# A change to a kernel

A Trainium2 kernel in Tile for eight cores. Each change is traced through the code before it is run; then its result is given, and at the end why.

## The inputs

From the reference program:

~~~python
D_MODEL = 1024
BATCH = 1
SEQ = 1024
DEPTH = 1
CTX_LEN = 256
GRID_W = 64
D_MIX = D_MODEL
D_LRU = D_MIX // 2
LRU_BLOCKS = 8
LRU_BLOCK_W = D_LRU // LRU_BLOCKS
CONV_W = 4
LRU_C = 8.0
GLA_HEADS = 4
D_GLA_V = D_MIX - D_LRU
D_GLA_K = D_GLA_V // 2
GLA_DK = D_GLA_K // GLA_HEADS
GLA_DV = D_GLA_V // GLA_HEADS
GATE_RANK = 16
GATE_TAU = 16.0
GLA_CHUNK = 64
N_EXPERTS = 32
TOP_K = 4
D_EXPERT = D_MODEL
SWIGLU_LIMIT = 7.0
SWIGLU_ALPHA = 1.702
MOE_BLOCK = 128
N_MOD = 6
DEEPNORM_ALPHA = (2.0 * DEPTH) ** 0.25
DEEPNORM_BETA = (8.0 * DEPTH) ** -0.25
LN_EPS = 1e-5
RMS_EPS = 1e-6
SPLIT_SIZES = (D_LRU, D_LRU, D_GLA_K, D_GLA_K, D_GLA_V, D_GLA_V, GATE_RANK)
D_IN = sum(SPLIT_SIZES)
SPLIT_POINTS = tuple(sum(SPLIT_SIZES[:i + 1]) for i in range(len(SPLIT_SIZES) - 1))
kernel_name = "hymba_rglru_gla_moe_dit_layer"
f32 = jnp.float32
~~~

The reference program's inputs, by name, type and shape, before any split over the cores:

~~~text
x: bfloat16 [1, 1024, 1024]
c: bfloat16 [1, 1024]
ctx: bfloat16 [1, 256, 1024]
c_ctx: bfloat16 [1024]
w_ada: bfloat16 [1, 1024, 6144]
b_ada: bfloat16 [1, 6144]
w_in: bfloat16 [1, 1024, 2576]
conv_w: bfloat16 [1, 4, 512]
conv_b: bfloat16 [1, 512]
lru_wa: bfloat16 [1, 2, 8, 64, 64]
lru_ba: bfloat16 [1, 2, 512]
lru_wx: bfloat16 [1, 2, 8, 64, 64]
lru_bx: bfloat16 [1, 2, 512]
lru_lam: bfloat16 [1, 2, 512]
gla_wa: bfloat16 [1, 2, 16, 256]
gla_ba: bfloat16 [1, 2, 256]
gla_norm_g: bfloat16 [1, 512]
w_out: bfloat16 [1, 1024, 1024]
ln1_g: bfloat16 [1, 1024]
ln1_b: bfloat16 [1, 1024]
w_router: bfloat16 [1, 1024, 32]
b_router: bfloat16 [1, 32]
w_gate: bfloat16 [1, 32, 1024, 1024]
b_gate: bfloat16 [1, 32, 1024]
w_up: bfloat16 [1, 32, 1024, 1024]
b_up: bfloat16 [1, 32, 1024]
w_down: bfloat16 [1, 32, 1024, 1024]
b_down: bfloat16 [1, 32, 1024]
ln2_g: bfloat16 [1, 1024]
ln2_b: bfloat16 [1, 1024]
~~~

## The kernel

This version passes the check below. Parts that the changes do not touch are left out, as marked.

~~~python
from contextlib import ExitStack
import concourse.bass as bass
from concourse import mybir
from concourse.masks import make_identity
BF = mybir.dt.bfloat16
F32 = mybir.dt.float32
F16 = mybir.dt.float16
I32 = mybir.dt.int32
U32 = mybir.dt.uint32
A = mybir.AluOpType
AF = mybir.ActivationFunctionType
AX = mybir.AxisListType
ALPHA = 2.0 ** 0.25
GROUPS = [list(range(8))]
ALL = ("core_a", "core_b", "hbm")
def input_shard_spec():
    return {
        "w_ada": (None, None, ALL),
        "b_ada": (None, ALL),
        "conv_w": (None, None, ALL),
        "conv_b": (None, ALL),
        "lru_wa": (None, None, ALL, None, None),
# ... lines 23 to 34 left out
def kernel(tc, ins, outs):
    nc = tc.nc
    V, S, G, T, SY = nc.vector, nc.scalar, nc.gpsimd, nc.tensor, nc.sync
    ET = mybir.EngineType
    es = ExitStack()
    arena = es.enter_context(tc.sbuf_pool(name="arena", bufs=1))
    per = es.enter_context(tc.sbuf_pool(name="per", bufs=1))
    dram = es.enter_context(tc.tile_pool(name="dram", bufs=1, space=bass.MemoryType.DRAM))
    names = {}
    def at(off, shape, dt, name):
        names[name] = names.get(name, 0) + 1
        return arena.tile(shape, dt, name="%s_%d" % (name, names[name]), offset=off)
    SLOT = [65536 + 16384 * i for i in range(7)]
# ... lines 48 to 50 left out
    pp = ps.enter_context(tc.psum_pool(name="pp", bufs=4))
    pt = ps.enter_context(tc.psum_pool(name="pt", bufs=2))
    pz = ps.enter_context(tc.psum_pool(name="pz", bufs=2))
    crow = per.tile([16, 128], BF, name="crow")
    S.dma_start(out=crow[0:8, :], in_=ins["c"][0, :].rearrange("(k p) -> k p", p=128))
    S.dma_start(out=crow[8:16, :], in_=ins["c_ctx"][:].rearrange("(k p) -> k p", p=128))
    sm = per.tile([128, 6], BF, name="sm")
# ... lines 58 to 61 left out
        SY.dma_start(out=wada[:, 2 * q:2 * q + 2, :], in_=wav[:, 2 * q:2 * q + 2, :])
# ... lines 63 to 71 left out
        SY.dma_start(out=wq[:, :, o:o + 64], in_=w_in[:, bass.ds(off, 64)].rearrange("(k p) n -> p k n", p=128))
    SY.dma_start(out=wq[:, :, 256:272], in_=w_in[:, 2560:2576].rearrange("(k p) n -> p k n", p=128))
    xraw = [at(SLOT[3] + 4096 * j, [128, 2, 1024], BF, "xraw") for j in range(5)]
    def loadx(eng, j):
        src = ins["x"][0, 256 * j:256 * j + 256, :] if j < 4 else ins["ctx"][0]
        eng.dma_start(out=xraw[j][:], in_=src.rearrange("(j p) n -> p j n", p=128))
    loadx(SY, 0)
    loadx(SY, 1)
    convw = per.tile([64, 4], BF, name="convw")
    SY.dma_start(out=convw[:], in_=ins["conv_w"][0].rearrange("t c -> c t"), allow_slow_non_contiguous=True)
    gw = per.tile([33, 2, 64], BF, name="gw")
    V.memset(gw[:], 0.0)
    wrx = per.tile([128, 2, 128], BF, name="wrx")
    V.memset(wrx[:], 0.0)
    SY.dma_start(out=gw[0:16], in_=ins["gla_wa"][0].rearrange("d r k -> r d k"))
    SY.dma_start(out=gw[32:33], in_=ins["gla_ba"][0:1])
    for d in range(2):
        SY.dma_start(out=sm[64 * d:64 * d + 64, 0:1], in_=ins["conv_b"][0:1, :].rearrange("o c -> c o"))
    SY.dma_start(out=sm[:, 1:2], in_=ins["lru_ba"][0].rearrange("d (c o) -> (d c) o", o=1))
    SY.dma_start(out=sm[:, 2:3], in_=ins["lru_bx"][0].rearrange("d (c o) -> (d c) o", o=1))
# ... lines 92 to 94 left out
    xown = per.tile([128, 1024], BF, name="xown")
    SY.dma_start(out=xown[:], in_=ins["x"][0, bass.ds(pid * 128, 128), :])
    gnb = per.tile([128, 512], BF, name="gnb")
    SY.dma_start(out=gnb[:], in_=ins["gla_norm_g"][0:1, :].broadcast_to([128, 512]))
    bgr = per.tile([64, 128], BF, name="bgr")
    SY.dma_start(out=bgr[0:32, :], in_=ins["b_gate"][0].rearrange("e (k p) -> (e k) p", p=128))
    SY.dma_start(out=bgr[32:64, :], in_=ins["b_up"][0].rearrange("e (k p) -> (e k) p", p=128))
    wrt = per.tile([128, 8, 32], BF, name="wrt")
    SY.dma_start(out=wrt[:], in_=ins["w_router"][0].rearrange("(k p) n -> p k n", p=128))
    bro = per.tile([1, 32], BF, name="bro")
    SY.dma_start(out=bro[:], in_=ins["b_router"][0:1, :])
    idb = per.tile([128, 128], BF, name="idb")
    make_identity(nc, idb[:])
    epsc = per.tile([128, 6], F32, name="epsc")
    for i, v in enumerate((1e-5, 1e-6, -2.0794415416798357, 1.0)):
        V.memset(epsc[:, i:i + 1], v)
    part_i = per.tile([128, 1], I32, name="part_i")
# ... lines 112 to 114 left out
    idf = per.tile([128, 128], F32, name="idf")
    V.tensor_copy(idf[:], idb[:])
    onesb = per.tile([128, 128], BF, name="onesb")
    V.memset(onesb[:], 1.0)
    cps = pt.tile([128, 16], BF, name="cps", tag="tr")
    T.transpose(cps[:], crow[:], idb[0:16, 0:16])
    cst = per.tile([128, 3, 16], F32, name="cst")
# ... lines 122 to 124 left out
    sil = per.tile([128, 2, 8], BF, name="sil")
    V.tensor_tensor(sil[:].rearrange("p v k -> p (v k)"), cst[:, 0, :], cst[:, 2, :], A.mult)
    aps = [pp.tile([128, 512], F32, name="ap%d" % i, tag="pp") for i in range(2)]
# ... lines 128 to 132 left out
    rv = per.tile([128, 8, 4, 4], BF, name="rv")
    G.memset(rv[:], 1.0)
    smk = per.tile([128, 20, 64], BF, name="smk")
    G.memset(smk[:], 1.0)
    G.memset(smk[:, :, 0:1], 0.0)
    part_f = per.tile([128, 1], F32, name="part_f")
    V.tensor_copy(part_f[:], part_i[:])
    iota_h = per.tile([128, 1152], F16, name="iota_h")
    V.tensor_copy(iota_h[:], iota_i[:])
    trash = per.tile([128, 2, 3], F32, name="trash")
# ... lines 143 to 145 left out
    tri = per.tile([128, 128], BF, name="tri")
    V.tensor_scalar(tri[:], iota_i[:, 0:128], part_f[:], None, A.is_ge)
    jrev = per.tile([128, 128], BF, name="jrev")
    prev_ = per.tile([128, 1], F32, name="prev_")
    V.tensor_scalar(prev_[:], part_f[:], -1.0, 127.0, A.mult, A.add)
    V.tensor_scalar(jrev[:], iota_i[:, 0:128], prev_[:], None, A.is_equal)
    m0 = per.tile([128, 128], BF, name="m0")
    V.tensor_copy(m0[:], tri[:])
    V.memset(m0[0:64, 64:128], 0)
    ahi = per.tile([128, 2, 128], BF, name="ahi")
# ... lines 156 to 159 left out
    sel = per.tile([16, 8, 128], BF, name="sel")
# ... lines 161 to 182 left out
    sp = per.tile([128, 4], F32, name="sp")
    S.preload_act_table_set("natural_log_exp_and_others")
    smf = per.tile([128, 6], F32, name="smf")
# ... lines 186 to 190 left out
    kh = per.tile([128, 2], F32, name="kh")
# ... lines 192 to 195 left out
    def xtrans(j):
        c0 = 256 + 256 * j if j < 4 else 0
        for h in range(2):
            tp = pt.tile([128, 8, 128], BF, name="tp", tag="tr")
            for k in range(8):
                T.transpose(tp[:, k, :], xraw[j][:, h, 128 * k:128 * k + 128], idb[:])
            dst = xT[:, :, c0 + 128 * h:c0 + 128 * h + 128]
            if h and j != 3:
                S.copy(dst, tp[:])
            else:
                V.tensor_copy(dst, tp[:])
# ... lines 207 to 213 left out
    mcp = pz.tile([128, 6, 16], F32, name="mcp", tag="pz")
    for j in range(6):
        T.transpose(mcp[:, j, :], modall[:, j * 128:j * 128 + 128], idf[0:16, 0:16])
    modb = per.tile([16, 768], BF, name="modb")
    G.tensor_copy(modb[:], modall[:])
    mcol = per.tile([128, 16, 2], F32, name="mcol")
# ... lines 220 to 222 left out
    scf = per.tile([128, 8, 2], F32, name="scf")
    V.tensor_scalar(scf[:], mcol[:, 8:16, :], 1.0, None, A.add)
    shb = per.tile([128, 8, 2], BF, name="shb")
# ... lines 226 to 232 left out
    pb = per.tile([128, 3, 2], F32, name="pb")
    def pbias(b, o, m):
        bp = pt.tile([128, 2], F32, name="bp", tag="tr")
        for k in range(8):
            T.matmul(bp[0:m, :], wq[:, k, o:o + m], shb[:, k, :], start=(k == 0), stop=(k == 7))
        V.tensor_copy(pb[0:m, b, :], bp[0:m, :])
    sink = dram.tile([2, 8], F32, name="sink")
    SY.dma_start(out=sink[0:1], in_=modall[0:1, 0:8])
    wg = at(SLOT[1], [128, 8, 1024], BF, "wg")
    for q in range(2):
        SY.dma_start(out=wg[:, 4 * q:4 * q + 4, 0:512], in_=w_in[512 * q:512 * q + 512, 512:1024].rearrange("(k p) n -> p k n", p=128))
        SY.dma_start(out=wg[:, 4 * q:4 * q + 4, 512:1024], in_=w_in[512 * q:512 * q + 512, 2048:2560].rearrange("(k p) n -> p k n", p=128))
    wo = at(SLOT[2], [128, 8, 1024], BF, "wo")
    for q in range(2):
        for h in range(2):
            SY.dma_start(out=wo[64 * h:64 * h + 64, 4 * q:4 * q + 4, :], in_=ins["w_out"][0, 512 * h + 256 * q:512 * h + 256 * q + 256, :].rearrange("(r p) n -> p r n", p=64))
    def load(i, chunks=8, slot=None):
        n = ("w_gate", "w_up", "w_down")[i % 3]
        w_ = at(SLOT[(3, 4, 5, 6, 0, 1, 2, 3, 4, 5, 6, 0)[i] if slot is None else slot], [128, 8, 1024], BF, "we")
        src = ins[n][0, i // 3].rearrange("(k p) n -> p k n", p=128)
        c = 8 // chunks
        for q in range(chunks):
            SY.dma_start(out=w_[:, c * q:c * q + c, :], in_=src[:, c * q:c * q + c, :])
        return w_
    WE = [load(i) for i in range(3)]
    yacc = [dram.tile([1408, 512], BF, name="yacc%d" % hf) for hf in range(2)]
    zero = per.tile([128, 512], BF, name="zero")
    G.memset(zero[:], 0.0)
    for hf in range(2):
        SY.dma_start(out=yacc[hf][0:1024, :].rearrange("(p a) n -> p a n", p=128), in_=zero[:].unsqueeze(1).broadcast_to([128, 8, 512]))
    def drow(n, off):
        t = at(off, [128, 1024], BF, n + "_b")
        SY.dma_start(out=t[:], in_=ins[n][0:1, :].broadcast_to([128, 1024]))
        return t
    chunks = ((256, 512, 0, wsx), (768, 512, 0, wsx), (0, 256, 1, wsc))
    lo, hi = slice(0, 64), slice(64, 128)
    def perm(t, c):
        return t.rearrange("p (w r) -> p r w", r=16)[:, 8 * c:8 * c + 8, :]
    def permr(t, c):
        rr = slice(15, 7, -1) if c == 0 else slice(7, None, -1)
        return t.rearrange("p (w r) -> p r w", r=16)[:, rr, ::-1]
    def nat(t):
        return t.rearrange("p (r w) -> p r w", w=64)
    def addb(eng, out, in_, b):
        if eng is V:
            V.tensor_scalar(out, in_, b, None, A.add)
        else:
            S.activation(out, in_, AF.Identity, bias=b)
    def proj(b, o, m, ci):
        c0, n, vec, w = chunks[ci]
        pj = pp.tile([128, 512], F32, name="pj", tag="pp")
        for k in range(8):
            T.matmul(pj[0:m, 0:n], w[:, k, o:o + m], xT[:, k, c0:c0 + n], start=(k == 0), stop=(k == 7))
        return pj
    def ev_alow(pj, ci):
        bias = pb[0:16, 2, chunks[ci][2]:chunks[ci][2] + 1]
        if ci < 2:
            addb(V, alow[0:16, 256 + 512 * ci:768 + 512 * ci], pj[0:16, 0:512], bias)
        else:
            addb(V, alow[0:16, 0:256], pj[0:16, 0:256], bias)
    def ev_xl(pj, ci):
        bias = pb[lo, 0, chunks[ci][2]:chunks[ci][2] + 1]
        if ci < 2:
            addb(V, xlp[:, 8 * ci:8 * ci + 8, 2:66], nat(pj[lo, 0:512]), bias)
        else:
            addb(V, xlc[:, 2:258], pj[lo, 0:256], bias)
    def ev_v(pj, ci, eng=S):
        bias = pb[hi, 0, chunks[ci][2]:chunks[ci][2] + 1]
        if ci < 2:
            addb(eng, perm(vch[:, 256:1280], ci), nat(pj[hi, 0:512]), bias)
        else:
            addb(eng, vch[:, 0:256], pj[hi, 0:256], bias)
    def ev_qk(pj, ci, t, rows, eng, half):
        bias = pb[rows, 1, chunks[ci][2]:chunks[ci][2] + 1]
        dst = slice(64 * half, 64 * half + 64)
        x = t[dst, t.shape[1] - 1024:]
        if ci < 2:
            addb(eng, (permr if half else perm)(x, ci), nat(pj[rows, 0:512]), bias)
        else:
            c = t[dst, 0:256]
            addb(eng, c[:, ::-1] if half else c, pj[rows, 0:256], bias)
    u = at(33536, [128, 1280], BF, "u")
    ti_ = at(36096, [128, 1280], BF, "ti")
    hs = at(38656, [128, 1280], BF, "hs")
    az = at(SLOT[0], [128, 1280], F32, "az")
    lag = at(SLOT[0] + 5120, [128, 1280], F32, "lag")
    bc = at(SLOT[0] + 10240, [128, 1280], F32, "bc")
    tr_ = at(SLOT[6], [128, 1280], F32, "tr")
    la_ = at(SLOT[6] + 5120, [128, 1280], F32, "la")
    a2 = at(SLOT[6] + 10240, [128, 1280], F32, "a2")
    zps = [None] * 3
    def zgate(i):
        z = pt.tile([128, 512], F32, name="z", tag="tr") if i == 0 else pz.tile([128, 512], F32, name="z", tag="pz")
        n = 256 if i == 0 else 512
        for d in range(2):
            if i == 0:
                rhs = alow[:, 0:256] if d == 0 else alow[:, 0:256][:, ::-1]
            else:
                v3 = alow[:, 256:1280].rearrange("p (r w) -> p w r", w=64)
                if d == 0:
                    rhs = v3[:, 32 * (i - 1):32 * i, :]
                else:
                    ws = slice(63, 31, -1) if i == 1 else slice(31, None, -1)
                    rhs = v3[:, ws, ::-1]
            out = z[64 * d:64 * d + 64, 0:n]
            if i:
                out = out.rearrange("p (w r) -> p w r", r=16)
            T.matmul(out, gw[:, d, :], rhs, start=True, stop=True)
        zps[i] = z
    PC = ((0, 256), (256, 512), (768, 512))
    def z_abs(i):
        c0, n = PC[i]
        S.activation(az[:, c0:c0 + n], zps[i][:, 0:n], AF.Abs)
    def z_exp(i):
        c0, n = PC[i]
        S.activation(az[:, c0:c0 + n], az[:, c0:c0 + n], AF.Exp, scale=-1.0)
    def z_ln(i):
        c0, n = PC[i]
        S.activation(az[:, c0:c0 + n], az[:, c0:c0 + n], AF.Ln, bias=epsc[:, 3:4])
    def z_la(i):
        c0, n = PC[i]
        V.scalar_tensor_tensor(lag[:, c0:c0 + n], zps[i][:, 0:n], 0.0, az[:, c0:c0 + n], A.min, A.subtract)
    def z_scan(i):
        c0, n = PC[i]
        V.tensor_tensor_scan(bc[:, c0:c0 + n], smk[:].rearrange("p c j -> p (c j)")[:, c0:c0 + n], lag[:, c0:c0 + n], 0.0, A.mult, A.add)
    def conv(ci):
        c0, n, vec, w = chunks[ci]
        cv = pp.tile([128, 512], F32, name="cv", tag="pp")
        for tap in range(4):
            rhs = xlc[:, tap:tap + 256] if ci == 2 else xlp[:, 8 * ci:8 * ci + 8, tap:tap + 64]
            out = cv[:, 0:n] if ci == 2 else nat(cv[:, 0:n])
            T.matmul(out, cdg[:, tap].rearrange("p d c -> p (d c)"), rhs, start=(tap == 0), stop=(tap == 3))
        return cv
    def ev_u(cv, ci):
        c0, n, vec, w = chunks[ci]
        V.tensor_scalar(u[0:64, c0:c0 + n], cv[0:64, 0:n], smf[0:64, 0:1], None, A.add)
    def ev_ur(cv, ci, eng):
        c0, n, vec, w = chunks[ci]
        rv0 = (768, 256, 0)[ci]
        addb(eng, u[64:128, rv0:rv0 + n][:, ::-1], cv[64:128, 0:n], smf[64:128, 0:1])
    def gates(p):
        c0, n = PC[p]
        for i, dst in ((0, tr_), (1, ti_)):
            gp = pz.tile([128, 512], F32, name="gp", tag="pz")
            T.matmul(gp[:, 0:n], wrx[:, i, :], u[:, c0:c0 + n], start=True, stop=True)
            S.activation(dst[:, c0:c0 + n], gp[:, 0:n], AF.Tanh, scale=0.5, bias=hb[:, i:i + 1])
    xtrans(2)
    V.tensor_copy(smf[:, 0:3], sm[:, 0:3])
    hb = per.tile([128, 2], F32, name="hb")
    V.tensor_scalar(hb[:], smf[:, 1:3], 0.5, None, A.mult)
    for k in range(8):
        if k < 5:
            G.tensor_scalar(wsc[:, k, :], wq[:, k, :], scf[:, k, 1:2], None, A.mult)
        else:
            S.activation(wsc[:, k, :], wq[:, k, :], AF.Copy, scale=scf[:, k, 1:2])
    pbias(2, 256, 16)
# ... lines 389 to 396 left out
    tp = pt.tile([128, 8, 128], BF, name="tp", tag="tr")
# ... lines 398 to 447 left out
    dct = per.tile([128, 20], F32, name="dct")
    dcz = per.tile([128, 20], F32, name="dcz")
# ... lines 450 to 456 left out
    uoT = per.tile([128, 8, 128], BF, name="uoT")
# ... lines 458 to 462 left out
    vp = pt.tile([128, 10, 64], BF, name="vp", tag="tr")
# ... lines 464 to 476 left out
    ev_qk(pq1, 1, q2, lo, S, 1)
    dce = at(SLOT[0], [128, 64, 19], F32, "dce")
    G.tensor_copy(dce[:], dcz[:, 0:19].unsqueeze(1).broadcast_to([128, 64, 19]))
    G.tensor_scalar(ti_[:], ti_[:], 1.0, None, A.add)
    G.tensor_tensor(ti_[:], ti_[:], u[:], A.mult)
    kps = []
    for lo_, n in ((0, 8), (8, 2)):
        kp = pt.tile([128, 8, 128], BF, name="kp", tag="tr")
# ... lines 485 to 487 left out
    vr = pp.tile([128, 8, 64], F32, name="vr", tag="pp")
    T.matmul(vr[:], jrev[:], vT[:, 2:10, 0:64][:, ::-1, :], start=True, stop=True)
    vc = pp.tile([128, 2, 64], F32, name="vc", tag="pp")
    T.matmul(vc[:], jrev[:], vT[:, 0:2, 0:64][:, ::-1, :], start=True, stop=True)
    V.tensor_copy(vT[:, 2:10, 64:128], vr[:])
    V.tensor_copy(vT[:, 0:2, 64:128], vc[:])
# ... lines 494 to 500 left out
    for g0 in (0, 8, 16):
        gn_ = min(8, 19 - g0)
        kva = pp.tile([128, 4, 64], F32, name="kva", tag="pp")
        kvb = pp.tile([128, 4, 64], F32, name="kvb", tag="pp")
        kvs = (kva, kvb)
        for j in range(gn_):
            c = g0 + j
            r0 = 64 * (c % 2)
            for d in range(2):
                T.matmul(kvs[c % 2][64 * d:64 * d + 64, j // 2, :], kdT[r0:r0 + 64, c // 2, 64 * d:64 * d + 64], vT[r0:r0 + 64, c // 2, 64 * d:64 * d + 64], start=True, stop=True)
        for par in range(2):
            m = (gn_ - par + 1) // 2
            V.tensor_tensor(kvn[:, g0 + par:g0 + gn_:2, :], kvs[par][:, 0:m, :], dct[:, g0 + par:g0 + gn_:2].unsqueeze(2).broadcast_to([128, m, 64]), A.mult)
    V.scalar_tensor_tensor(a2[:], a2[:], 1.0, tr_[:], A.add, A.mult)
    stm = at(55936, [128, 8, 2, 128], BF, "stm")
    for hf in range(2):
        for d in range(2):
            sc_ = pp.tile([128, 4, 128], F32, name="sc_", tag="pp")
            for j in range(4):
                p0 = 128 * (4 * hf + j)
                T.matmul(sc_[:, j, :], kd[64 * d:64 * d + 64, 256 + p0:256 + p0 + 128], qd[64 * d:64 * d + 64, p0:p0 + 128], start=True, stop=True)
            scb = at(48896 + 1024 * (2 * hf + d), [128, 4, 128], BF, "scb")
            S.copy(scb[:], sc_[:])
            G.tensor_tensor(stm[:, 4 * hf:4 * hf + 4, d, :], scb[:], m0[:].unsqueeze(1).broadcast_to([128, 4, 128]), A.mult)
    gs = at(24832, [128, 512], BF, "gs")
    garg = at(25856, [128, 2, 512], BF, "garg")
    gmix = at(27904, [128, 8, 2, 64], BF, "gmix")
    ggs = []
    for hf in range(2):
        gg = pz.tile([128, 512], F32, name="gg", tag="pz")
# ... lines 531 to 541 left out
    for d in range(2):
        h_ = slice(64 * d, 64 * d + 64)
        V.tensor_copy(Sb[h_, d], Sx[h_])
    S.preload_act_table_set("sqrt_and_others")
# ... lines 546 to 549 left out
    for hf in range(2):
        op = pp.tile([128, 512], F32, name="op", tag="pp")
        for j in range(4):
            pr = 4 * hf + j
            o_ = op[64:128, 128 * j:128 * j + 128]
            T.matmul(o_, vT[:, 2 + pr, 0:64], stm[:, pr, 0, :], start=(j == 0), stop=False, skip_group_check=True)
            T.matmul(o_, vT[:, 9 - pr, 64:128], stm[:, 7 - pr, 1, ::-1], start=False, stop=False, skip_group_check=True)
            for c2 in range(2):
                c = 2 * pr + c2
                o2 = op[64:128, 128 * j + 64 * c2:128 * j + 64 * c2 + 64]
                T.matmul(o2, Sb[:, 0, :, c + 3], qd[:, 64 * c:64 * c + 64], start=False, stop=False, skip_group_check=True)
                c = 15 - c
                T.matmul(o2, Sb[:, 1, :, c + 3], qd[:, 64 * c:64 * c + 64][:, ::-1], start=False, stop=(j == 3 and c2 == 1), skip_group_check=True)
        S.copy(ysend[64:128, :].rearrange("p (r w) -> p w r", w=64)[:, 32 * hf:32 * hf + 32, :], op[64:128, :].rearrange("p (w r) -> p w r", r=16))
    V.scalar_tensor_tensor(gmix[:, :, 1, :], garg[:, 1, :].rearrange("p (r c) -> p r c", r=8), 1.0, ggs[1][:].rearrange("p (r c) -> p r c", r=8), A.add, A.mult)
# ... lines 565 to 567 left out
    for hf in range(2):
        hp = pp.tile([128, 512], F32, name="hp", tag="pp")
        T.matmul(hp[0:64, :], idb[:, 0:64], hs[:, 256 + 512 * hf:768 + 512 * hf], start=True, stop=False)
        T.matmul(hp[0:64, :], idb[:, 64:128], hrev[:, 512 * hf:512 * hf + 512], start=False, stop=True)
        if hf:
            V.tensor_copy(ysend[0:64, 512:1024], hp[0:64, :])
        else:
            S.copy(ysend[0:64, 0:512], hp[0:64, :])
    gtp = pt.tile([128, 8, 128], BF, name="gtp", tag="tr")
    for R in range(8):
        T.transpose(gtp[:, R, :], gmix[:, R].rearrange("p h c -> p (h c)"), idb[:])
    gate = at(20480, [128, 8, 128], BF, "gate")
    S.copy(gate[:], gtp[:])
    yrecv = at(12288, [128, 8, 128], BF, "yrecv")
    with tc.collective(replica_groups=GROUPS, shared_outs=[yrecv[:]], sems=2) as cc:
        incs = [cc.remote_dma_broadcast_einops(yrecv[h_], ysend[h_], remote_sem=cc.sems[i], rearrange="R p (S t) -> S p R t") for i, h_ in enumerate((hi, lo))]
        for i, h_ in enumerate((hi, lo)):
            cc.wait_inc(cc.sems[i], incs[i], acquire=[yrecv[h_]], expected_ns=5000)
    sink3 = dram.tile([1, 8], BF, name="sink3")
    SY.dma_start(out=sink3[:], in_=yrecv[0:1, 0, 0:8])
    l1g = drow("ln1_g", 47872)
    l1b = drow("ln1_b", 49920)
    bdn = at(33792, [32, 1024], BF, "bdn")
    SY.dma_start(out=bdn[:], in_=ins["b_down"][0])
    WE += [load(3), load(4)]
    gt = at(52224, [128, 8, 384], BF, "gt")
    up = at(58368, [128, 8, 384], BF, "up")
    obs = []
    for i in range(6):
        t = at(36864 + 1024 * i, [128, 512], BF, "ob")
        G.memset(t[:], 0.0)
        obs.append(t)
    def bcast(off, nm, to=None, add=0.0, eng=None):
        t = per.tile([128, 1024], BF, name=nm) if to is None else at(to, [128, 1024], BF, nm)
        for hf in range(2):
            p_ = pp.tile([128, 512], F32, name="p_", tag="pp")
            a0 = off + 512 * hf
            while a0 < off + 512 * hf + 512:
                R = a0 // 768
                a1 = min(off + 512 * hf + 512, 768 * (R + 1))
                T.matmul(p_[:, a0 - off - 512 * hf:a1 - off - 512 * hf], sel[:, R, :], modb[:, a0 - 768 * R:a1 - 768 * R], start=True, stop=True)
                a0 = a1
            if hf:
                V.tensor_scalar(t[:, 512 * hf:512 * hf + 512], p_[:], add, None, A.add)
            else:
                S.activation(t[:, 512 * hf:512 * hf + 512], p_[:], AF.Copy, bias=add)
        return t
    S.preload_act_table_set("natural_log_exp_and_others")
    g1b = bcast(2048, "g1b")
    A1b = bcast(4096, "A1b", 43776, add=1.0)
    B1b = bcast(3072, "B1b", 45824)
    btmp = at(30720, [128, 1024], BF, "btmp")
    osq = at(0, [128, 8, 128], BF, "osq")
    V.tensor_tensor(osq[64:128], yrecv[64:128], yrecv[64:128], A.mult)
    ssp = pz.tile([128, 4, 128], F32, name="ssp", tag="pz")
    oq4 = osq[:].rearrange("p (h w) t -> p h w t", w=2)
    for w in range(2):
        T.matmul(ssp[64:128], onesb[64:128, 0:64], oq4[64:128, :, w, :], start=(w == 0), stop=(w == 1))
    for i in range(7):
        wrm = pz.tile([128, 512], F32, name="wrm", tag="pz")
        T.matmul(wrm[:], idb[:], wo[:, i, 0:512], start=True, stop=True)
    yT = at(2048, [128, 8, 128], BF, "yT")
    V.tensor_tensor(yT[64:128], yrecv[64:128], gate[64:128], A.mult)
    rst = at(4096, [128, 4, 128], BF, "rst")
# ... lines 632 to 635 left out
    V.tensor_tensor(yT[0:64], yrecv[0:64], gate[0:64], A.mult)
    V.tensor_tensor(yt4[64:128], yt4[64:128], rst[64:128].unsqueeze(2).broadcast_to([64, 4, 2, 128]), A.mult)
    V.tensor_tensor(btmp[:], l1b[:], A1b[:], A.mult)
    V.tensor_tensor(B1b[:], B1b[:], btmp[:], A.add)
    V.tensor_tensor(A1b[:], A1b[:], l1g[:], A.mult)
    zp = per.tile([128, 1024], F32, name="zp")
    stt_ = per.tile([128, 2, 6], F32, name="l1st")
    for hf in range(2):
        yp = pp.tile([128, 512], F32, name="yp", tag="pp")
        for R in range(8):
            T.matmul(yp[:], yT[:, R, :], wo[:, R, 512 * hf:512 * hf + 512], start=(R == 0), stop=(R == 7))
        s_ = slice(512 * hf, 512 * hf + 512)
        V.tensor_tensor(zp[:, s_], yp[:], g1b[:, s_], A.mult)
        V.scalar_tensor_tensor(zp[:, s_], xown[:, s_], ALPHA, zp[:, s_], A.mult, A.add)
        V.bn_stats(stt_[:, hf, :], zp[:, s_])
    def rstd(st, nm):
        mv = per.tile([128, 4], F32, name=nm + "mv")
        V.bn_aggr(mv[:, 0:2], st[:])
        S.activation(mv[:, 2:3], mv[:, 1:2], AF.Ln, bias=epsc[:, 0:1])
        S.activation(mv[:, 2:3], mv[:, 2:3], AF.Exp, scale=-0.5)
        V.scalar_tensor_tensor(mv[:, 3:4], mv[:, 0:1], -1.0, mv[:, 2:3], A.mult, A.mult)
        return mv
    mv = rstd(stt_, "l1")
    hx = at(6144, [128, 1024], BF, "hx")
    zn = at(8192, [128, 1024], BF, "zn")
    S.activation(zn[:, 512:1024], zp[:, 512:1024], AF.Identity, scale=mv[:, 2:3], bias=mv[:, 3:4])
    V.tensor_scalar(zn[:, 0:512], zp[:, 0:512], mv[:, 2:3], mv[:, 3:4], A.mult, A.add)
    V.tensor_tensor(zn[:, 0:512], zn[:, 0:512], A1b[:, 0:512], A.mult)
    V.tensor_tensor(hx[:, 0:512], zn[:, 0:512], B1b[:, 0:512], A.add)
    V.tensor_tensor(zn[:, 512:1024], zn[:, 512:1024], A1b[:, 512:1024], A.mult)
    V.tensor_tensor(hx[:, 512:1024], zn[:, 512:1024], B1b[:, 512:1024], A.add)
    hbuf = dram.tile([1024, 1024], BF, name="hbuf")
    with tc.collective(replica_groups=GROUPS, shared_outs=[hbuf[:]], sems=1) as cc:
        (rs,) = cc.sems
        inc = cc.remote_dma_broadcast_einops(hbuf[:], hx[:], remote_sem=rs, repeat="R p n -> S (R p) n")
        cc.wait_inc(rs, inc, acquire=[hbuf[:]], expected_ns=10000)
    hT = at(10240, [128, 8, 128], BF, "hT")
    tp = pt.tile([128, 8, 128], BF, name="tp", tag="tr")
# ... lines 674 to 677 left out
    lgp = pp.tile([128, 32], F32, name="lgp", tag="pp")
    for k in range(8):
        T.matmul(lgp[:], hT[:, k, :], wrt[:, k, :], start=(k == 0), stop=False)
    T.matmul(lgp[:], onesb[0:1, :], bro[:], start=False, stop=True)
    lg = per.tile([128, 32], F32, name="lg")
    V.tensor_copy(lg[:], lgp[:])
    m8 = per.tile([128, 8], F32, name="m8")
    V.max(m8[:], lg[:])
    nmx = per.tile([128, 2], F32, name="nmx")
    V.tensor_scalar(nmx[:, 0:1], m8[:, 0:1], -1.0, None, A.mult)
    ew = per.tile([128, 32], F32, name="ew")
    S.activation(ew[:], lg[:], AF.Exp, bias=nmx[:, 0:1])
    V.scalar_tensor_tensor(ew[:], lg[:], m8[:, 3:4], ew[:], A.is_ge, A.mult)
    V.reduce_sum(nmx[:, 1:2], ew[:], axis=AX.X)
    V.reciprocal(nmx[:, 1:2], nmx[:, 1:2])
    V.tensor_scalar(ew[:], ew[:], nmx[:, 1:2], None, A.mult)
    wTp = pt.tile([128, 128], F32, name="wTp", tag="tr")
    T.transpose(wTp[0:32, :], ew[:], idf[:])
    wT = per.tile([32, 128], F32, name="wT")
    V.tensor_copy(wT[:], wTp[0:32, :])
    w4 = at(28672, [4, 8, 128], F32, "w4")
    with tc.collective(replica_groups=GROUPS, shared_outs=[w4[:]], sems=1) as cc:
        (rs,) = cc.sems
        inc = cc.remote_dma_broadcast_einops(w4[:], wT[:], remote_sem=rs, rearrange="R (S e) t -> S e R t")
        cc.wait_inc(rs, inc, acquire=[w4[:]], expected_ns=5000)
    G.memset(gt[:], 0.0)
    G.memset(up[:], 0.0)
    sink4 = dram.tile([1, 8], BF, name="sink4")
    SY.dma_start(out=sink4[:], in_=hbuf[0:1, 0:8])
    WE += [load(5)]
    offs = per.tile([128, 12, 4], F32, name="offs")
    for sb in range(3):
        G.memset(offs[:, 4 * sb, :], -384.0 * sb)
        for b in range(3):
            G.memset(offs[:, 4 * sb + 1 + b, :], -384.0 * sb - 128.0 * b)
    wkp = pt.tile([128, 8, 4], F32, name="wkp", tag="tr")
    for R in range(8):
        T.transpose(wkp[:, R, :], w4[:, R, :], idf[0:4, 0:4])
    msk = per.tile([128, 8, 4], BF, name="msk")
    V.tensor_scalar(msk[:], wkp[:], 0.0, None, A.is_gt)
    pos = pp.tile([128, 8, 4], F32, name="pos", tag="pp")
    for s in range(1, 8):
        T.matmul(pos[:, s:8, :], onesb[:], msk[:, 0:8 - s, :], start=(s == 1), stop=False, skip_group_check=True)
    T.matmul(pos[:], tri[:], msk[:], start=False, stop=True, skip_group_check=True)
    cntp = pp.tile([128, 4], F32, name="cntp", tag="pp")
    for R in range(8):
        T.matmul(cntp[:], onesb[:], msk[:, R, :], start=(R == 0), stop=(R == 7))
    V.tensor_copy(rv[:, :, :, 2], wkp[:])
    slot = per.tile([128, 8, 4], F32, name="slot")
    V.tensor_tensor(slot[:], pos[:], msk[:], A.mult)
    V.tensor_scalar(slot[:], slot[:], -1.0, None, A.add)
    ge = per.tile([128, 4, 32], BF, name="ge")
    slf = slot[:].rearrange("p r e -> p (r e)")
    for b in range(4):
        V.tensor_scalar(ge[:, b, :], slf, 128.0 * b, None, A.is_ge)
    bm = per.tile([128, 3, 32], BF, name="bm")
    V.tensor_tensor(bm[:], ge[:, 0:3, :], ge[:, 1:4, :], A.subtract)
    jm = per.tile([128, 32], F32, name="jm")
    V.scalar_tensor_tensor(jm[:], ge[:, 1, :], -128.0, slf, A.mult, A.add)
    V.scalar_tensor_tensor(jm[:], ge[:, 2, :], -128.0, jm[:], A.mult, A.add)
    rvb = per.tile([128, 32, 3, 4], BF, name="rvb")
    V.tensor_tensor(rvb[:], bm[:].rearrange("p b q -> p q b").unsqueeze(3).broadcast_to([128, 32, 3, 4]), rv[:].rearrange("p r e c -> p (r e) c").unsqueeze(2).broadcast_to([128, 32, 3, 4]), A.mult)
    fx = per.tile([128, 4, 3], F32, name="fx")
    gi = per.tile([128, 4, 3, 2], U32, name="gi")
    ft = per.tile([128, 2, 3], F32, name="ft")
    cnt = per.tile([128, 4], F32, name="cnt")
    cf = per.tile([128, 12, 4], F32, name="cf")
    cnti = per.tile([128, 14, 4], I32, name="cnti")
    cmx = per.tile([128, 1], F32, name="cmx")
    def gather(gi_, rot=[0]):
        xgs = []
        for b in range(3):
            xg = at(12288 + 2048 * (rot[0] % 6), [128, 1024], BF, "xg")
            rot[0] += 1
            G.indirect_dma_start(out=xg[:], out_offset=None, in_=hbuf[:], in_offset=bass.IndirectOffsetOnAxis(ap=gi_[:, b, 0:1], axis=0))
            xgs.append(xg)
        return xgs
    def index_a(e):
        oh = at(43008 + 2048 * (e % 2), [128, 8, 128], BF, "oh")
        for R in range(8):
            V.tensor_scalar(oh[:, R, :], iota_h[:, 0:128], jm[:, 4 * R + e:4 * R + e + 1], None, A.is_equal)
        return oh
    def index_b(e, oh):
        ip = pz.tile([128, 3, 4], F32, name="ip", tag="pz")
        for R in range(8):
            T.matmul(ip[:].rearrange("p b c -> p (b c)"), oh[:, R, :], rvb[:, 4 * R + e, :, :].rearrange("p b c -> p (b c)"), start=(R == 0), stop=(R == 7))
        V.tensor_copy(ft[:, 0, :], ip[:, :, 0])
        V.tensor_tensor(gi[:, e, :, 0], ip[:, :, 1], ft[:, 0, :], A.add)
        V.tensor_tensor(ft[:, 0, :], ip[:, :, 1], ft[:, 0, :], A.add)
        V.tensor_tensor(ft[:, 1, :], ip[:, :, 3], trash[:, 1, :], A.mult)
        V.tensor_tensor(ft[:, 0, :], ft[:, 0, :], trash[:, 0, :], A.add)
        V.tensor_tensor(gi[:, e, :, 1], ft[:, 0, :], ft[:, 1, :], A.add)
        V.tensor_scalar(fx[:, e, :], ip[:, :, 2], 1.0 / 1.702, None, A.mult)
        return gather(gi[:, e])
    xgs = [index_b(0, index_a(0))]
    V.tensor_copy(cnt[:], cntp[:])
    V.tensor_tensor(cf[:], offs[:], cnt[:].unsqueeze(1).broadcast_to([128, 12, 4]), A.add)
    cf4 = cf[:].rearrange("p (s r) e -> p s r e", r=4)
    V.tensor_scalar(cf4[:, :, 0, :], cf4[:, :, 0, :], 64.0, 384.0, A.max, A.min)
    V.tensor_scalar(cf4[:, :, 1:4, :], cf4[:, :, 1:4, :], 0.0, 512.0, A.max, A.mult)
    V.tensor_scalar(cf4[:, :, 1:4, :], cf4[:, :, 1:4, :], 1.0, 512.0, A.max, A.min)
    V.tensor_copy(cnti[:, 0:12, :], cf[:])
    V.tensor_copy(cnti[:, 13, :], cnt[:])
    V.reduce_max(cmx[:], cnt[:], axis=AX.X)
    V.tensor_copy(cnti[:, 12, 0:1], cmx[:])
    xgs.append(index_b(1, index_a(1)))
    bgp = pt.tile([128, 64], BF, name="bgp", tag="tr")
    T.transpose(bgp[:], bgr[:], idb[0:64, 0:64])
    bgc = per.tile([128, 64], F32, name="bgc")
    V.tensor_copy(bgc[:, 0:32], bgp[:, 0:32])
    V.tensor_scalar(bgc[:, 32:64], bgp[:, 32:64], 1.0, None, A.add)
    wTb = per.tile([32, 128], BF, name="wTb")
    V.tensor_copy(wTb[:], wT[:])
    g2b = bcast(5120, "g2b")
    V.tensor_scalar(zp[:], zp[:], mv[:, 2:3], mv[:, 3:4], A.mult, A.add)
    V.tensor_tensor(zp[:], zp[:], l1g[:], A.mult)
    V.tensor_tensor(zp[:], zp[:], l1b[:], A.add)
    bdt = at(47104, [128, 1024], F32, "bdt")
    for hf in range(2):
        s_ = slice(512 * hf, 512 * hf + 512)
        p_ = pp.tile([128, 512], F32, name="p_", tag="pp")
        T.matmul(p_[:], wTb[:], bdn[:, s_], start=True, stop=True)
        V.tensor_tensor(bdt[:, s_], p_[:], g2b[:, s_], A.mult)
    sink2 = dram.tile([1, 8], BF, name="sink2")
    SY.dma_start(out=sink2[:], in_=xgs[0][2][0:1, 0:8])
    WE += [load(6)]
    S.preload_act_table_set("silu_and_others")
    mo = ExitStack()
    mp = mo.enter_context(tc.sbuf_pool(name="mp", bufs=1))
    acts = [at(6144 * i, [128, 8, 384], BF, "act") for i in range(2)]
    def index(e, sb):
        oh = at(43008, [128, 8, 384], BF, "oh")
        for R in range(8):
            V.tensor_scalar(oh[:, R, :], iota_h[:, 384 * sb:384 * sb + 384], slot[:, R, e:e + 1], None, A.is_equal)
        ip = pp.tile([128, 512], F32, name="ip", tag="pp")[:, 0:12].rearrange("p (b c) -> p b c", c=4)
        for b in range(3):
            for R in range(8):
                T.matmul(ip[:, b, :], oh[:, R, 128 * b:128 * b + 128], rv[:, R, e, :], start=(R == 0), stop=(R == 7))
        iv = mp.tile([128, 3, 4], F32, name="iv", tag="iv")
        V.tensor_copy(iv[:], ip)
        f_ = mp.tile([128, 3, 3], F32, name="f_", tag="f_")
        V.tensor_tensor(f_[:, :, 0], iv[:, :, 0], iv[:, :, 1], A.add)
        V.tensor_tensor(f_[:, :, 1], iv[:, :, 3], trash[:, 1, :], A.mult)
        V.tensor_tensor(f_[:, :, 1], f_[:, :, 1], trash[:, 0, :], A.add)
        V.tensor_tensor(f_[:, :, 1], f_[:, :, 0], f_[:, :, 1], A.add)
        w_ = mp.tile([128, 3], F32, name="w_", tag="w_")
        V.tensor_scalar(w_[:], iv[:, :, 2], 1.0 / 1.702, None, A.mult)
        g_ = mp.tile([128, 3, 2], U32, name="g_", tag="g_")
        V.tensor_copy(g_[:], f_[:, :, 0:2])
        return w_, g_
    def trans(xgs_, rot=[0]):
        xgT = at(24576 + 6144 * (rot[0] % 2), [128, 8, 384], BF, "xgT")
        rot[0] += 1
        for b in range(3):
            tx = pt.tile([128, 8, 128], BF, name="tx", tag="tr")
            for k in range(8):
                T.transpose(tx[:, k, :], xgs_[b][:, 128 * k:128 * k + 128], idb[:])
            V.tensor_copy(xgT[:, 0:5, 128 * b:128 * b + 128], tx[:, 0:5])
            S.copy(xgT[:, 5:8, 128 * b:128 * b + 128], tx[:, 5:8])
        return xgT
    ENG = ((T, ET.PE), (S, ET.Activation), (V, ET.DVE))
    def setregs(sb, es_, base):
        out = [[None] * 4 for _ in es_]
        for eng, et in ENG:
            ap = cnti[0:1, 4 * sb:4 * sb + 4, :] if len(es_) == 4 else cnti[0:1, 4 * sb:4 * sb + 4, es_[0]:es_[0] + 1]
            _, vals = nc.values_load_multi_w_load_instructions(ap, engines=(et,), min_val=1, max_val=512)
            for i, n_ in enumerate(vals):
                row, k = i // len(es_), i % len(es_)
                r_ = eng.shape_register(base + i)
                eng.move_shape([r_], [[(1, n_), (1, 1), (1, 1), (1, 1)]])
                out[k][row] = (out[k][row] or []) + [r_]
        return [(o[0], o[1:]) for o in out]
    def gateup(e, xgT, w1, w2, act, regs, hook=None):
        rT, rS, rV = regs
        def fin(h):
            V.tensor_scalar(up[:, h, :].shape_from_register(rV), up[:, h, :].shape_from_register(rV), 8.0, -6.0, A.min, A.max)
            V.tensor_tensor(act[:, h, :], up[:, h, :], gt[:, h, :], A.mult)
        for h in range(8):
            p1 = pp.tile([128, 512], F32, name="p1", tag="pp")
            for k in range(8):
                T.matmul(p1[:, 0:384].shape_from_register(rT), w1[:, k, 128 * h:128 * h + 128], xgT[:, k, :].shape_from_register(rT), start=(k == 0), stop=(k == 7))
            V.tensor_scalar(gt[:, h, :].shape_from_register(rV), p1[:, 0:384].shape_from_register(rV), bgc[:, 8 * e + h:8 * e + h + 1], 7.0, A.add, A.min)
            p2 = pp.tile([128, 512], F32, name="p2", tag="pp")
            for k in range(8):
                T.matmul(p2[:, 0:384].shape_from_register(rT), w2[:, k, 128 * h:128 * h + 128], xgT[:, k, :].shape_from_register(rT), start=(k == 0), stop=(k == 7))
            S.activation(gt[:, h, :].shape_from_register(rS), gt[:, h, :].shape_from_register(rS), AF.Silu, scale=1.702)
            S.activation(up[:, h, :].shape_from_register(rS), p2[:, 0:384].shape_from_register(rS), AF.Identity, bias=bgc[:, 32 + 8 * e + h:32 + 8 * e + h + 1])
            if h:
                fin(h - 1)
            if hook:
                hook(h)
        fin(7)
    prev = [[], []]
    def down(act, w3, w_, g_, regs, hf, last=False, extra=False):
        s_ = slice(512 * hf, 512 * hf + 512)
        sc = []
        for b in range(3):
            rT, rS, rV = regs[b]
            ob = obs[3 * hf + b]
            pdn = pz.tile([128, 512], F32, name="pdn", tag="pz")
            for k in range(8):
                T.matmul(pdn[:].shape_from_register(rT), act[:, k, 128 * b:128 * b + 128], w3[:, k, s_].shape_from_register(rT), start=(k == 0), stop=(k == 7))
            if b % 2:
                V.tensor_scalar(ob[:].shape_from_register(rV), pdn[:].shape_from_register(rV), w_[:, b:b + 1], None, A.mult)
            else:
                S.activation(ob[:].shape_from_register(rS), pdn[:].shape_from_register(rS), AF.Copy, scale=w_[:, b:b + 1])
            sc.append(G.indirect_dma_start(out=yacc[hf][:], out_offset=bass.IndirectOffsetOnAxis(ap=g_[:, b, 1:2], axis=0), in_=ob[:], in_offset=None, compute_op=A.add).ins)
        if extra:
            return
        for b in range(3):
            for o in range(b):
                if not last or b == 1:
                    tc.declare_no_dep(sc[b], sc[o], reason="disjoint rows")
                else:
                    tc.add_manual_dep(sc[b], sc[o].name, mybir.DependencyInfo(mybir.DependencyClass.Sync, mybir.DependencyReason.DATA), reason="all blocks")
            for o in prev[hf]:
                tc.add_manual_dep(sc[b], o.name, mybir.DependencyInfo(mybir.DependencyClass.Sync, mybir.DependencyReason.DATA), reason="experts in order")
        prev[hf] = sc
    regs = setregs(0, range(4), 0)
    xgT = trans(xgs[0])
    ohs = {}
    def hook0(h):
        if h == 2:
            ohs[2] = index_a(2)
        if h == 4:
            xgs.append(index_b(2, ohs[2]))
            ohs[3] = index_a(3)
        if h == 6:
            V.scalar_tensor_tensor(zp[:], zp[:], ALPHA, bdt[:], A.mult, A.add)
    for e in range(4):
        gateup(e, xgT, WE[3 * e], WE[3 * e + 1], acts[e % 2], regs[e][0], None if e else hook0)
        if e == 0:
            WE += [load(7), load(8)]
            cm = nc.values_load(cnti[0:1, 12, 0:1], min_val=0, max_val=1024)
        if e == 1:
            WE += [load(10)]
        if e < 3:
            xgT = trans(xgs[e + 1])
        if e == 0:
            xgs.append(index_b(3, ohs[3]))
        if e < 3:
            for hf in range(2):
                down(acts[e % 2], WE[3 * e + 2], fx[:, e], gi[:, e], regs[e][1], hf)
        if e == 0:
            WE += [load(9)]
        if e == 1:
            WE += [load(11)]
    with tc.If(cm > 384):
        for e in range(4):
            cr = nc.values_load(cnti[0:1, 13, e:e + 1], min_val=0, max_val=1024)
            with tc.If(cr > 384):
                ws = [load(3 * e + i, slot=1 + i) for i in range(3)]
                for sb in (1, 2):
                    w_, g_ = index(e, sb)
                    xgT = trans(gather(g_))
                    rg = setregs(sb, [e], 16)[0]
                    gateup(e, xgT, ws[0], ws[1], acts[0], rg[0])
                    for hf in range(2):
                        down(acts[0], ws[2], w_, g_, rg[1], hf, extra=True)
    l2g = at(47104, [128, 1024], BF, "l2g")
    l2b = at(49152, [128, 1024], BF, "l2b")
    SY.dma_start(out=l2g[:], in_=ins["ln2_g"][0:1, :].broadcast_to([128, 1024]))
    SY.dma_start(out=l2b[:], in_=ins["ln2_b"][0:1, :].broadcast_to([128, 1024]))
    yr = [at(SLOT[1] + 8192 * hf, [128, 8, 512], BF, "yr") for hf in range(2)]
    for hf in range(2):
        down(acts[1], WE[11], fx[:, 3], gi[:, 3], regs[3][1], hf, True)
    with tc.collective(replica_groups=GROUPS, shared_outs=[t[:] for t in yr], shared_ins=[t[0:1024, :] for t in yacc], sems=2) as cc:
        incs = [cc.remote_dma_broadcast_einops(yr[hf][:], yacc[hf][0:1024, :], remote_sem=cc.sems[hf], rearrange="R (S p) n -> S p R n") for hf in range(2)]
        for hf in range(2):
            cc.wait_inc(cc.sems[hf], incs[hf], acquire=[yr[hf][:]], acquire_for_writing=[yacc[hf][0:1024, :]], expected_ns=8000 + 3000 * hf)
    S.preload_act_table_set("natural_log_exp_and_others")
    st2 = per.tile([128, 2, 6], F32, name="l2st")
    for hf in range(2):
        s_ = slice(512 * hf, 512 * hf + 512)
        ms = pp.tile([128, 512], F32, name="ms", tag="pp")
        for R in range(8):
            T.matmul(ms[:], idb[:], yr[hf][:, R, :], start=(R == 0), stop=(R == 7))
        mt = at(14336 + 2048 * hf, [128, 512], F32, "mt")
        V.tensor_tensor(mt[:], ms[:], g2b[:, s_], A.mult)
        V.tensor_tensor(zp[:, s_], zp[:, s_], mt[:], A.add)
        V.bn_stats(st2[:, hf, :], zp[:, s_])
    mv = rstd(st2, "l2")
    fo = [at(12288 + 1024 * hf, [128, 512], BF, "fo") for hf in range(2)]
    S.activation(fo[1][:], zp[:, 512:1024], AF.Identity, scale=mv[:, 2:3], bias=mv[:, 3:4])
    V.tensor_scalar(fo[0][:], zp[:, 0:512], mv[:, 2:3], mv[:, 3:4], A.mult, A.add)
    for hf in range(2):
        s_ = slice(512 * hf, 512 * hf + 512)
        V.tensor_tensor(fo[hf][:], fo[hf][:], l2g[:, s_], A.mult)
        V.tensor_tensor(fo[hf][:], fo[hf][:], l2b[:, s_], A.add)
    every = [at(SLOT[2] + 8192 * hf, [128, 8, 512], BF, "every") for hf in range(2)]
    ov = outs[0][0].rearrange("(r p) n -> p r n", p=128)
    with tc.collective(replica_groups=GROUPS, shared_outs=[t[:] for t in every], sems=2) as cc:
        incs = [cc.remote_dma_broadcast_einops(every[hf][:], fo[hf][:], remote_sem=cc.sems[hf], repeat="R p n -> S p R n") for hf in range(2)]
        for hf in range(2):
            cc.wait_inc(cc.sems[hf], incs[hf], acquire=[every[hf][:]], expected_ns=5000 + 2000 * hf)
    for hf in range(2):
# ... lines 974 to 979 left out
~~~

## The check

Each version is built for the chip and then run in the instruction-level simulator with its race detector on. The run must end, and the outputs must be finite and agree with the reference within bounds. A version can fail by a data race, a semaphore race, a deadlock, NaN or inf, wrong values, a read of memory that it has not written, or a refusal by the build. The simulator fills memory that was never written with NaN and refuses most reads of bytes that still belong to an earlier tile. Tile gives a tile its slot at its first write; tiles of one tag take their slots in the order in which the code first writes them, while other ready work may be reordered; a deadlock over slots is found when the kernel is built.

## Change 1, to the kernel above

~~~diff
--- before.py
+++ after.py
@@ -922,11 +922,18 @@
             WE += [load(9)]
         if e == 1:
             WE += [load(11)]
+    l2g = at(47104, [128, 1024], BF, "l2g")
+    l2b = at(49152, [128, 1024], BF, "l2b")
+    SY.dma_start(out=l2g[:], in_=ins["ln2_g"][0:1, :].broadcast_to([128, 1024]))
+    SY.dma_start(out=l2b[:], in_=ins["ln2_b"][0:1, :].broadcast_to([128, 1024]))
+    yr = [at(SLOT[1] + 8192 * hf, [128, 8, 512], BF, "yr") for hf in range(2)]
+    for hf in range(2):
+        down(acts[1], WE[11], fx[:, 3], gi[:, 3], regs[3][1], hf, True)
     with tc.If(cm > 384):
         for e in range(4):
             cr = nc.values_load(cnti[0:1, 13, e:e + 1], min_val=0, max_val=1024)
             with tc.If(cr > 384):
-                ws = [load(3 * e + i, slot=1 + i) for i in range(3)]
+                ws = [load(3 * e + i, slot=(4, 5, 6)[i]) for i in range(3)]
                 for sb in (1, 2):
                     w_, g_ = index(e, sb)
                     xgT = trans(gather(g_))
@@ -934,13 +941,6 @@
                     gateup(e, xgT, ws[0], ws[1], acts[0], rg[0])
                     for hf in range(2):
                         down(acts[0], ws[2], w_, g_, rg[1], hf, extra=True)
-    l2g = at(47104, [128, 1024], BF, "l2g")
-    l2b = at(49152, [128, 1024], BF, "l2b")
-    SY.dma_start(out=l2g[:], in_=ins["ln2_g"][0:1, :].broadcast_to([128, 1024]))
-    SY.dma_start(out=l2b[:], in_=ins["ln2_b"][0:1, :].broadcast_to([128, 1024]))
-    yr = [at(SLOT[1] + 8192 * hf, [128, 8, 512], BF, "yr") for hf in range(2)]
-    for hf in range(2):
-        down(acts[1], WE[11], fx[:, 3], gi[:, 3], regs[3][1], hf, True)
     with tc.collective(replica_groups=GROUPS, shared_outs=[t[:] for t in yr], shared_ins=[t[0:1024, :] for t in yacc], sems=2) as cc:
         incs = [cc.remote_dma_broadcast_einops(yr[hf][:], yacc[hf][0:1024, :], remote_sem=cc.sems[hf], rearrange="R (S p) n -> S p R n") for hf in range(2)]
         for hf in range(2):
~~~

### Trace

1. The diff in order.
 - Hunk 1a puts `l2g` (47104), `l2b` (49152), their two SY loads, the two `yr` tiles (`SLOT[1]`) and the last `down(acts[1], WE[11], ...)` ahead of `with tc.If(cm > 384)`.
 - Hunk 1b changes the overflow weights from slots 1, 2, 3 to 4, 5, 6.
 - Hunk 2 deletes the same seven lines after the If. Engines, tags and shapes of the moved lines stay as they were.

2. Slots 4, 5, 6. The table `(3, 4, 5, 6, 0, 1, 2, 3, 4, 5, 6, 0)` places `WE[8]` in 4, `WE[9]` in 5, `WE[10]` in 6 and `WE[11]` in 0. Is any of them read after the overflow loads? `WE[8]` is last read by `down` for e=2, and `WE[9]` and `WE[10]` by `gateup` for e=3; all stand before the If. `WE[11]` in slot 0 is not touched. Each overflow weight is 8*1024*2 = 16384 bytes, exactly one slot. The next expert's three loads reuse the slots after the previous trip's readers. This place closes.

3. `yr`. The two tiles are 8192 bytes each, 81920 to 98304, which is slot 1. Their first write is the collective after the If, so creating the tiles earlier takes no bytes. The overflow weights no longer use slot 1, so no conflict arises there.

4. The moved `down`. `acts[1]` is at 6144 to 12288 and was written by `gateup` of e=3 before the move. The overflow branch writes `acts[0]` (0 to 6144) and xg buffers (12288 to 24576). `WE[11]`, `fx`, `gi` and `regs[3]` exist already. Its scatters wait on `prev[hf]` and, with `last` true, block 2 on blocks 0 and 1.

5. Do the overflow scatters now race with those of e=3? They are `compute_op=A.add` into the same `yacc[hf]`. The Trainium skill, on DMA, warns that accumulating DMAs beside another access to the same bytes lose updates unless the earlier semaphore is awaited. With `extra=True` the function returns before any `declare_no_dep`, so the tracked dependence on `yacc[hf]` remains for them, and the collective after the If reads `yacc` after both. The `obs` tiles are likewise tracked as reused. Nothing here is left unordered by the printed lines.

6. `l2g` and `l2b`. Each is 1024*2 = 2048 bytes: `l2g` covers 47104 to 49152 and `l2b` 49152 to 51200. The earlier occupant `bdt` covers 47104 to 51200 and is last read by `hook0` at h=6 of e=0, so the loads themselves can be placed.

7. Who else writes there between the load and the use? The readers are `V.tensor_tensor(fo[hf][:], fo[hf][:], l2g[:, s_], A.mult)` and the `l2b` addition, both after the final LayerNorm. Between them now stands the If, whose `index` has `oh = at(43008, [128, 8, 384], BF, "oh")`. Its size is 8*384*2 = 6144 bytes, so it covers 43008 to 49152. That overlaps the whole of `l2g`, bytes 47104 to 49152. It stops exactly at `l2b`, which is clear. The smaller `oh` of `index_a` ends at 47104 and is also clear.

8. What happens to that overlap? `index(e, sb)` is traced for e=0, sb=1 whatever the run-time value of `cm`, so the allocator meets it even when no expert overflows. The write of `oh` needs `l2g` released. The release of `l2g` waits for all its accessors, the last being the `fo` multiply for hf=1. That multiply needs `mv` from `rstd(st2, "l2")`, hence `zp`, hence `yr`, hence the collective reading `yacc`, which follows the If's scatters into `yacc`. The If is scheduled as one unit, so it cannot finish until `oh` has its bytes. The cycle is: `oh` waits for `l2g`, and `l2g` waits for work behind the If.

9. Could the order of first writes dissolve it by placing `oh` before `l2g`? The `l2g` load is issued in code order ahead of the If, and overlapping tiles of the arena are taken in that order. Before the change the loads followed the If, so `oh` was finished before `l2g` took the bytes; the move removes exactly that.

10. Remaining places. `gt` (52224 to 58368), `up` (58368 to 64512) and xgT (24576 to 36864) do not meet `l2g` or `l2b`, and `obs` ends at 43008.

11. Weighing. The single fault is the 2048-byte overlap of `oh` with the still-live `l2g`. It does not depend on data, because both branches are built. The expected form is a slot cycle found when the kernel is built; were the allocator to let `oh` overwrite those bytes, a stale-tile read of `l2g` would be the alternative. The slot cycle comes first.

Verdict before the run: it deadlocks (chance of passing: 5 in 100).

### Result

The version deadlocked.

~~~text
concourse.bass_interp.DeadlockException: Deadlock detected!
Tile oh_5_3283 (needed by I-3240, BassTileConditionalBlock from kernel.py::932) is waiting for a slot of tag 'offset=43008 bytes=6144 bufs=1 align_bytes=32' of pool 'arena' (bufs=1); live tiles on the bytes of that tag's free slots: l2g_1_3156.
If tiles on the same bytes must be live at the same time, give one of them other bytes, for example with offset= or a larger ring window.
Core 0, ins I-7409, InstRemoteDMABroadcastHostgenTriggerAnt from kernel.py::944 deadlocked waiting for instruction I-7369, InstDMACopy from kernel.py::884 to complete in instruction I-7409
Core 0, ins I-7409, InstRemoteDMABroadcastHostgenTriggerAnt from kernel.py::944 deadlocked waiting for instruction I-6366, InstDMACopy from kernel.py::884 to complete in instruction I-7409
Core 0, ins I-7409, InstRemoteDMABroadcastHostgenTriggerAnt from kernel.py::944 deadlocked waiting for instruction I-3240, BassTileConditi
~~~

## Trying a fix

Steps 7 to 9 already found it: `oh_5_3283` is the overflow `oh` of `index` (43008, 6144 bytes), needed by the block I-3240 at line 932, and `l2g_1_3156` holds its bytes from 47104. The message is cut at "BassTileConditi". `l2g` needs bytes untouched until `fo`; `SLOT[3]` supplies them.

~~~diff
--- before.py
+++ after.py
@@ -923,5 +923,5 @@
         if e == 1:
             WE += [load(11)]
-    l2g = at(47104, [128, 1024], BF, "l2g")
+    l2g = at(SLOT[3], [128, 1024], BF, "l2g")
     l2b = at(49152, [128, 1024], BF, "l2b")
     SY.dma_start(out=l2g[:], in_=ins["ln2_g"][0:1, :].broadcast_to([128, 1024]))
~~~

`SLOT[3]` last held `WE[7]`, finished with `gateup` of e=2; the overflow weights now use slots 4 to 6, `yr` slot 1 and `every` slot 2, so no printed line writes `l2g`'s 2048 bytes again. `oh` then ends at `l2b`. The remaining risk is the order of the last expert's scatters, the overflow scatters and the collective on `yacc`, which the deadlock may have hidden, and a use of slot 3 in the left-out tail. Both look unlikely. Chance of passing: 83 in 100.

The patched version passed the check.

The run confirms that moving `l2g` to `SLOT[3]` removes the cycle; it was not run on a chip. The patch cures the fault for the check: the `l2g` load and the last `down` stay ahead of the If, so no part of the change is given up, and no other printed place needs mending. Whether the overflow branch was taken is not shown. That the left-out tail leaves slot 3 alone was a guess.

## Why change 1 failed

Of arena tiles that overlap, Tile keeps the first writes in program order, each waiting for the last use of the tiles written earlier on its bytes; an If is scheduled as one unit. The first rule is settled from the tools' source. The message bears out the second, since it is the conditional block I-3240 as a whole that needs `oh`.

On a chip. The build stops while the instructions are being ordered, so no program exists and nothing reaches a chip.

The trace in hindsight. Steps 7 to 9 decided it, and they hold. The result settles the doubt left in step 11: `l2g` was kept live and the build stopped, with no overwrite of its bytes. The failing version never reached the order of the scatters that step 5 examines. The patched version has that order and passed, but the result does not show whether its overflow arm ran.

To carry over. When a tile with a fixed arena offset is loaded earlier, ahead of an If, compare its byte range with every tile first written inside that If. If they overlap and any use of the earlier tile has to wait for the If, directly or through other work, the build deadlocks, whatever the run-time condition is.
